# A change to a kernel

A Trainium2 kernel in Tile. Each change is traced through the code before it is run; then its result is given, and at the end why.

## The inputs

From the reference program:

~~~python
D_MODEL = 1024
BATCH = 1
SEQ = 512
DEPTH = 1
MIX_WIDTH = D_MODEL
SSM_WIDTH = MIX_WIDTH // 2
ATTN_WIDTH = MIX_WIDTH - SSM_WIDTH
SSM_GROUP = 16
SSM_GROUPS = SSM_WIDTH // SSM_GROUP
SSM_STATE = 64
HEAD_DIM = 64
N_HEADS = ATTN_WIDTH // HEAD_DIM
IDX_HEADS = 8
IDX_DIM = 64
TOPK_MAX = 256
QBLOCK = 32
NUM_BUCKETS = 32
MAX_DISTANCE = 128
EPS = 1e-6
DT_MIN = 1e-3
DT_MAX = 1e-1
SPLITS = (SSM_WIDTH, SSM_WIDTH, ATTN_WIDTH, ATTN_WIDTH, ATTN_WIDTH, ATTN_WIDTH,
          IDX_HEADS * IDX_DIM, IDX_DIM, IDX_HEADS)
IN_WIDTH = 2 * SSM_WIDTH + 4 * ATTN_WIDTH + IDX_HEADS * IDX_DIM + IDX_DIM + IDX_HEADS
kernel_name = "hybrid_s5_dsa_parallel_heads"
~~~

The reference program's inputs, by name, type and shape:

~~~text
x: float32 [1, 512, 1024]
c: float32 [1, 1024]
rel_bias: float32 [32, 8]
norm_g: float32 [1, 1024]
w_ada: float32 [1, 1024, 3072]
b_ada: float32 [1, 3072]
w_in: float32 [1, 1024, 3656]
q_gain: float32 [1, 64]
k_gain: float32 [1, 64]
a_re: float32 [1, 32, 64]
a_im: float32 [1, 32, 64]
log_dt: float32 [1, 32]
b_re: float32 [1, 32, 64, 16]
b_im: float32 [1, 32, 64, 16]
c_re: float32 [1, 32, 16, 64]
c_im: float32 [1, 32, 16, 64]
d_skip: float32 [1, 512]
w_glu: float32 [1, 512, 512]
b_glu: float32 [1, 512]
w_out: float32 [1, 1024, 1024]
~~~

## The kernel

This version passes the check below. Parts that the changes do not touch are left out, as marked.

~~~python
import bisect
import math
from contextlib import ExitStack
import numpy as np
import concourse.bass as bass
import concourse.tile as tile
from concourse import mybir
from concourse._compat import with_exitstack
F32 = mybir.dt.float32
F32R = mybir.dt.float32r
BF16 = mybir.dt.bfloat16
I32 = mybir.dt.int32
AF = mybir.ActivationFunctionType
ALU = mybir.AluOpType
AX = mybir.AxisListType
def _rearrange(arr, pattern, sizes):
    def parse(side):
        out, group = [], None
        for w in side.replace("(", " ( ").replace(")", " ) ").split():
            if w == "(":
                group = []
            elif w == ")":
# ... lines 23 to 29 left out
    left, right = (parse(s) for s in pattern.split("->"))
# ... lines 31 to 40 left out
class View:
    def __init__(self, base, arr, chain, dtype):
        self.base, self.arr, self.chain, self.dtype = base, arr, chain, dtype
    shape = property(lambda self: self.arr.shape)
    def _step(self, arr, fn, dtype=None):
        return View(self.base, arr, self.chain + (fn,), dtype or self.dtype)
    def __getitem__(self, key):
        return self._step(self.arr[key], lambda x: x[key])
    def rearrange(self, pattern, **sizes):
        return self._step(_rearrange(self.arr, pattern, sizes), lambda x: x.rearrange(pattern, **sizes))
    def unsqueeze(self, axis):
        return self._step(np.expand_dims(self.arr, axis), lambda x: x.unsqueeze(axis))
    def to_broadcast(self, shape):
        return self._step(np.broadcast_to(self.arr, shape), lambda x: x.to_broadcast(shape))
    def bitcast(self, dtype):
        return self._step(self.arr, lambda x: x.bitcast(dtype), dtype)
    def raw(self, shape, fn):
        return self._step(np.broadcast_to(np.int8(0), shape), fn)
    def real(self):
        x = self.base.made
        for fn in self.chain:
            x = fn(x)
        return x
class Tile(View):
    def __init__(self, plan, pool, name, shape, dtype):
        super().__init__(self, np.broadcast_to(np.int8(0), tuple(shape)), (), dtype)
        self.pool, self.name, self.made, self.slot = pool, name, None, None
        self.writer, self.readers, self.users = None, [], []
        self.left = 0
class Op:
    __slots__ = ("n", "ways", "reads", "writes", "deps", "succ", "stage", "prio", "wait", "ready", "need")
ACT_SETS = {AF.Silu: "silu", AF.Sin: "silu", AF.Sqrt: "sqrt", AF.Exp: "exp", AF.Tanh: "exp",
            AF.Gelu_apprx_tanh: "gelu"}
def _free(v):
    return int(np.prod(v.shape[1:])) if isinstance(v, View) else 1
def _cost(eng, method, args, kw):
    vs = [a for a in list(args) + list(kw.values()) if isinstance(a, View)]
    out = kw.get("out", args[0] if args else None)
    ps = any(v.base.pool == "psum" for v in vs)
    n = max(_free(v) for v in vs)
    if eng == "PE":
        if method == "transpose":
            return 0.84 * args[2].shape[1] + 1
        lhs, rhs = args[1], args[2]
# ... lines 85 to 96 left out
        if method in ("tensor_copy", "tensor_scalar", "tensor_scalar_mul") and not ps:
# ... lines 98 to 102 left out
    if eng == "POOL":
        if method == "memset":
            return 100 + 0.6 * n
        if method == "tensor_scalar":
            return 162 + 0.832 * n + 83 * any(isinstance(a, View) for a in args[2:])
        if method == "tensor_copy":
            return 150 + 3.3 * n
        if method in ("iota", "affine_select"):
            return 140 + 0.85 * n
        bc = any(0 in v.arr.strides[1:] and len(v.chain) > 0 and v.base.arr.size != v.arr.size for v in vs)
        return 148 + (2.1 if bc else 1.667) * n
    return 50
class Plan:
    LAT = 110
    LAT_PE = 170
    def __init__(self, slots, stages, window, keep):
        self.slots, self.stages, self.window, self.keep = slots, stages, window, keep
        self.ops, self.stage = [], None
        self.count = {}
    def tile(self, pool, name, shape, dtype=F32, early=False):
        t = Tile(self, pool, name, shape, dtype)
        t.early = early
        return t
    def record(self, ways):
        op = Op()
        op.n, op.ways, op.stage = len(self.ops), ways, self.stage
        eng, method, args, kw = ways[0]
        out = [args[0] if "out" not in kw else kw["out"]]
        if "accum_out" in kw:
            out.append(kw["accum_out"])
        if method == "tensor_tensor_reduce":
            out.append(args[7])
        w = []
        for v in out:
            if isinstance(v, View) and v.base not in w:
                w.append(v.base)
        r = []
        for v in list(args) + list(kw.values()):
            if isinstance(v, View) and not any(v is o for o in out) and v.base not in r:
                r.append(v.base)
        op.reads, op.writes, op.deps, op.succ = r, w, set(), []
        for t in r:
            if t.writer is None:
                raise ValueError(f"{t.name} is read before it is written")
            op.deps.add(t.writer)
        for t in w:
            if t.writer is not None:
                op.deps.add(t.writer)
            op.deps.update(t.readers)
            t.writer, t.readers = op.n, []
        for t in r:
            if t not in w:
                t.readers.append(op.n)
        for t in set(r) | set(w):
            t.users.append(op.n)
        op.deps.discard(op.n)
        self.count[op.stage] = self.count.get(op.stage, 0) + 1
        self.ops.append(op)
    def schedule(self):
        ops, seen, held = self.ops, {}, []
        for op in ops:
            t0, span = self.stages[op.stage]
            i = seen[op.stage] = seen.get(op.stage, -1) + 1
            op.prio = t0 + span * i / self.count[op.stage]
            op.wait, op.ready, op.need = len(op.deps), 0.0, []
            for d in op.deps:
                ops[d].succ.append(op.n)
        for op in ops:
            for t in op.writes:
                if t.users[0] == op.n and t.pool in self.slots:
                    t.left = len(t.users)
                    (held if t.early else op.need).append(t)
        engines = ("PE", "DVE", "ACT", "POOL", "SP")
        free = dict.fromkeys(engines, 0.0)
        hw = dma = 0.0
        slots = {p: [(0.0, s) for s in range(k)] for p, k in self.slots.items()}
        for t in held:
            t.slot = slots[t.pool].pop(0)[1]
        avail = {e: [] for e in engines}
        end, order, table = [0.0] * len(ops), [], None
        pending = sorted(range(len(ops)), key=lambda n: ops[n].prio)
        done, front = [False] * len(ops), 0
        def enter(op):
            for e, *_ in op.ways:
                avail[e].append(op)
        for op in ops:
            if not op.wait:
                enter(op)
        costs = {}
        want = {p: sorted(o.prio for o in ops for t in o.need if t.pool == p) for p in self.slots}
        while len(order) < len(ops):
            while done[pending[front]]:
                front += 1
            limit = ops[pending[front]].prio + self.window
            pick = None
            for e in engines:
                here = free[e]
                for op in avail[e]:
                    if op.need:
                        if op.prio > limit:
                            continue
                        r, ok = op.ready, True
                        for p in {t.pool for t in op.need}:
                            k = sum(t.pool == p for t in op.need)
                            ahead = min(self.keep[p], bisect.bisect_left(want[p], op.prio))
                            if len(slots[p]) < k + ahead:
                                ok = False
                                break
                            r = max(r, sorted(slots[p])[k - 1][0])
                        if not ok:
                            continue
                    else:
                        r = op.ready
                    start = max(r, here)
# ... lines 217 to 226 left out
                    if len(op.ways) > 1:
                        fin = {}
                        for w in op.ways:
                            c = costs.get((op.n, w[0]))
                            if c is None:
                                c = costs[op.n, w[0]] = _cost(*w)
                            fin[w[0]] = max(r, free[w[0]]) + c
                        if fin[e] > min(fin.values()) + 350:
                            continue
                    pick = (key, e, op, start)
            if pick is None:
                left = [o for o in ops if not done[o.n]]
                raise RuntimeError("no instruction can be placed: " + str(
                    [(o.n, o.stage, o.ways[0][1], [t.name for t in o.need]) for o in left[:12]])
                    + str({p: len(v) for p, v in slots.items()}))
            _, e, op, start = pick
            way = next(w for w in op.ways if w[0] == e)
            for t in op.need:
                del want[t.pool][bisect.bisect_left(want[t.pool], op.prio)]
                best = min(slots[t.pool])
                slots[t.pool].remove(best)
                t.slot = best[1]
            if e == "SP":
                v = next(a for a in list(way[2]) + list(way[3].values()) if isinstance(a, View))
                size = v.arr.size * (2 if v.dtype == BF16 else 4)
                hw = max(hw, start) + 450
                free[e] = start + 60
                dma = max(dma, hw + 900) + size / 335.0
                fin = dma + 900
            else:
                c = costs.get((op.n, e))
                if c is None:
                    c = _cost(*way)
                if e == "ACT":
# ... lines 261 to 271 left out
            for n in op.succ:
                o = ops[n]
                o.ready = max(o.ready, fin)
                o.wait -= 1
                if not o.wait:
                    enter(o)
            for t in set(op.reads) | set(op.writes):
# ... lines 279 to 284 left out
    def issue(self, order, engines, make):
        for op, (eng, method, args, kw) in order:
            for t in op.writes:
                if t.made is None:
                    t.made = make(t)
            val = lambda a: a.real() if isinstance(a, View) else a
            getattr(engines[eng], method)(*[val(a) for a in args], **{k: val(a) for k, a in kw.items()})
class Eng:
    def __init__(self, plan, name):
        self._plan, self._name = plan, name
    def __getattr__(self, method):
        return lambda *a, **k: self._plan.record([(self._name, method, a, k)])
SEQ, D = 512, 1024
NK = D // 128
HEADS, HD = 8, 64
EPS = 1e-6
MAGIC = 1.5 * 2.0 ** 23
BIG = 1e30
TWO_PI = 2.0 * math.pi
LN2_HI = 0.693359375
LN2_LO = -2.12194440e-4
SIN_SCALE = 6.283185
SLOTS = {"t2": 66, "raw": 4, "ws": 8, "w2": 4, "psum": 8, "m8": 8}
BYTES = {"t2": 2048, "raw": 4096, "ws": 4096, "w2": 2560, "m8": 32}
KEEP = {"t2": 10, "raw": 1, "ws": 2, "w2": 2, "psum": 2, "m8": 2}
WINDOW = 60.0
STAGES = {
# ... lines 312 to 325 left out
def _two_pi_parts():
    c1 = np.float32(6.28125)
    r = TWO_PI - float(c1)
    c2 = (np.array(r, np.float32).view(np.uint32) & np.uint32(0xFFFFE000)).view(np.float32)
    return float(c1), float(c2), float(np.float32(r - float(c2)))
def bucket_rows():
    dist = np.maximum(511 - np.arange(640), 0)
    big = 16 + (np.log(np.maximum(dist, 1).astype(np.float32) / np.float32(16))
                / np.float32(math.log(8)) * np.float32(16)).astype(np.int32)
    b = np.where(dist < 16, dist, np.minimum(big, 31))
    return (np.arange(32)[:, None] == b[None, :]).astype(np.float32)
def record(P, a, out):
    V, S, G, T, N = (Eng(P, e) for e in ("DVE", "ACT", "POOL", "PE", "SP"))
    def stage(name):
        P.stage = name
    def t2(name, dtype=F32, shape=(128, 512)):
        return P.tile("t2", name, shape, dtype)
    def bank(name):
        return P.tile("psum", name, (128, 512))
    def small(name, shape, dtype=F32):
        return P.tile("const", name, shape, dtype)
    def f(v):
        return v.bitcast(F32)
    def hi(dst, src, only="APV"):
        ways = [("ACT", "activation", (dst, src, AF.Copy), {}),
                ("POOL", "tensor_scalar", (dst, src, 1.0, 1.0), dict(op0=ALU.mult, op1=ALU.mult)),
                ("DVE", "tensor_copy", (dst, src), {})]
        P.record([w for w in ways if w[0][0].replace("D", "V") in only])
    def tt(op, dst, x, y, only="VP"):
        ways = [("DVE", "tensor_tensor", (dst, x, y), dict(op=op)), ("POOL", "tensor_tensor", (dst, x, y), dict(op=op))]
        P.record([w for w in ways if w[0][0].replace("D", "V") in only])
    def lo(dst, src, h):
        tt(ALU.subtract, dst, src, f(h))
    def evac(dst, src):
        P.record([("ACT", "activation", (dst, src, AF.Copy), {}), ("DVE", "tensor_copy", (dst, src), {})])
    def mm3(o, lh, ll, rh, rl, first, last):
        T.matmul(o, lh, rh, start=first, stop=False)
        T.matmul(o, lh, rl, start=False, stop=False)
        T.matmul(o, ll, rh, start=False, stop=last)
# ... lines 365 to 367 left out
    w_ada = a["w_ada"][0].rearrange("(k p) n -> p k n", p=128)
# ... lines 369 to 371 left out
    ident = small("ident", [128, 128])
    G.memset(ident, 1.0)
    G.affine_select(out=ident, in_=ident, pattern=[[1, 128]], compare_op=ALU.is_equal,
                    fill=0.0, base=0, channel_multiplier=-1)
# ... lines 376 to 380 left out
    pc = bank("pc")
    T.transpose(pc[:, 0:8], cs, ident[0:8, 0:8])
    cpad = small("cpad", [128, 8, 32])
    G.memset(cpad, 0.0)
    V.tensor_copy(cpad[:, :, 0], pc[:, 0:8])
    stage("x")
    xt = []
    for j in range(4):
        for hf in range(2):
            xj = t2(f"x{j}{hf}")
            N.dma_start(xj, xv[:, j, hf * 512:(hf + 1) * 512])
            xt.append(xj)
    ss = small("ss", [128, 8])
    for j in range(4):
        for hf in range(2):
            junk = t2("junk")
            S.activation(junk, xt[2 * j + hf], AF.Square, accum_out=ss[:, 2 * j + hf:2 * j + hf + 1])
    ms = small("ms", [128, 4])
    ssv = ss.rearrange("p (j h) -> p j h", h=2)
    V.tensor_add(ms, ssv[:, :, 0], ssv[:, :, 1])
    V.tensor_scalar(ms, ms, 1.0 / D, EPS, op0=ALU.mult, op1=ALU.add)
    def rsqrt(dst, src, shape, nm):
        r, t = small(nm + "_s", shape), small(nm + "_t", shape)
        S.activation(r, src, AF.Sqrt)
        V.reciprocal(dst, r)
        V.tensor_mul(t, dst, dst)
        V.tensor_mul(t, t, src)
        V.tensor_scalar(t, t, -0.5, 1.5, op0=ALU.mult, op1=ALU.add)
        V.tensor_mul(dst, dst, t)
    rstd = small("rstd", [128, 4])
    rsqrt(rstd, ms, [128, 4], "rs")
    for hf in range(2):
        for j in range(4):
            xj = xt[2 * j + hf]
            P.record([("DVE", "tensor_scalar", (xj, xj, rstd[:, j:j + 1], None), dict(op0=ALU.mult)),
                      ("POOL", "tensor_scalar", (xj, xj, rstd[:, j:j + 1], 1.0), dict(op0=ALU.mult, op1=ALU.mult)),
                      ("ACT", "activation", (xj, xj, AF.Copy), dict(scale=rstd[:, j:j + 1]))])
    stage("cols")
    stg = small("stg", [128, 128])
    ld2 = small("ld2", [48, 2])
    G.memset(stg, 0.0)
    N.dma_start(stg[48:72, :], a["b_ada"][0].rearrange("(r p) -> r p", p=128))
    N.dma_start(stg[72:80, :], a["norm_g"][0].rearrange("(r p) -> r p", p=128))
    N.dma_start(stg[80:84, :], a["b_glu"][0].rearrange("(r p) -> r p", p=128))
    N.dma_start(stg[0:16, :], a["a_re"][0].rearrange("(m h) p -> m (h p)", h=2))
    N.dma_start(stg[16:32, :], a["a_im"][0].rearrange("(m h) p -> m (h p)", h=2))
    N.dma_start(ld2[32:48, :], a["log_dt"][0].rearrange("(m h) -> m h", h=2))
    for r in range(4):
        N.dma_start(stg[84:100, 32 * r:32 * r + 32], a["d_skip"][0].rearrange("(m c) -> m c", c=32))
    for r, nm in ((100, "q_gain"), (101, "k_gain")):
        for h in range(2):
            N.dma_start(stg[r:r + 1, h * 64:(h + 1) * 64], a[nm])
    V.tensor_copy(stg[32:48, :].rearrange("m (h p) -> m h p", h=2),
                  ld2[32:48, :].unsqueeze(2).to_broadcast([16, 2, 64]))
    pst = bank("pst")
    T.transpose(pst[:, 0:128], stg, ident)
    pcol = small("pcol", [128, 104])
    V.tensor_copy(pcol, pst[:, 0:104])
    ar, ai, ldt = pcol[:, 0:16], pcol[:, 16:32], pcol[:, 32:48]
    b_sh, b_sc, gcol = pcol[:, 48:56], pcol[:, 56:64], pcol[:, 72:80]
    bglu, dsk = pcol[:, 80:84], pcol[:, 84:100]
    gains = small("gains", [128, 2])
    V.tensor_scalar_mul(gains[:, 0:1], pcol[:, 100:101], -0.125)
    V.tensor_copy(gains[:, 1:2], pcol[:, 101:102])
    hbglu = small("hbglu", [128, 4])
    V.tensor_scalar_mul(hbglu, bglu, 0.5)
    stage("mod0")
    hT_hi, hT_lo = [], []
    p_idx = [P.tile("psum", f"pi{o}", (128, 512), early=True) for o in range(5)]
    for b, (k0, nk) in enumerate(((0, 1), (1, 1), (2, 2), (4, 2), (6, 2))):
        stage(f"mod{b}")
        w = 128 * nk
        pm = bank("pm")
        for kk in range(0, NK, 2 // nk):
            wa = t2("wa", shape=(128, 2 // nk, 2, w))
            for e in range(2 // nk):
                N.dma_start(wa[:, e], w_ada[:, kk + e, 0:2048].rearrange("p (s n) -> p s n", s=2)
                            [:, :, 128 * k0:128 * k0 + w])
            for e in range(2 // nk):
                g = (kk + e) % 4
                T.matmul(pm[32 * g:32 * g + 32, 0:2 * w], cpad[:, kk + e, :],
                         wa[:, e].rearrange("p s n -> p (s n)"), start=(kk + e < 4), stop=(kk + e >= 4))
        rr = t2("modrow", shape=(128, 2 * w))
        evac(rr, pm[:, 0:2 * w])
        pmt = bank("pmt")
        for i in range(2 * nk):
            T.transpose(pmt[:, i * 128:(i + 1) * 128], rr[:, i * 128:(i + 1) * 128], ident)
        m4 = small(f"m4{b}", [128, 2, nk])
        V.tensor_reduce(m4, pmt[:, 0:2 * w].rearrange("p (s i g r) -> p s i g r", s=2, g=4, r=32)[:, :, :, :, 0],
                        axis=AX.X, op=ALU.add)
        Ac, Bc = small(f"Ac{b}", [128, nk]), small(f"Bc{b}", [128, nk])
        V.tensor_add(Bc, m4[:, 0], b_sh[:, k0:k0 + nk])
        V.tensor_add(Ac, m4[:, 1], b_sc[:, k0:k0 + nk])
        V.scalar_tensor_tensor(Ac, Ac, 1.0, gcol[:, k0:k0 + nk], op0=ALU.add, op1=ALU.mult)
        for k in range(k0, k0 + nk):
# ... lines 476 to 486 left out
            wr = P.tile("raw", "wr", [128, 584], F32)
            N.dma_start(wr, w_in[:, k, 3072:3656])
            wh, wl = P.tile("ws", "wh", [128, 584], F32R), P.tile("ws", "wl", [128, 584], F32R)
# ... lines 490 to 505 left out
    G.affine_select(out=causal, in_=causal, pattern=[[-1, 128]], compare_op=ALU.is_ge,
                    fill=-BIG, base=0, channel_multiplier=1)
# ... lines 508 to 517 left out
    G.iota(nrow, pattern=[[1, 128]], base=0, channel_multiplier=0, allow_small_or_imprecise_dtypes=True)
# ... lines 519 to 523 left out
    serial = [0]
    def st(shape=(128, 16), dtype=F32):
        serial[0] += 1
        return small(f"st{serial[0]}", shape, dtype)
    def exp_exact(src):
        k, r, q, e = st(), st(), st(), st(dtype=I32)
        V.tensor_scalar(k, src, 1.0 / math.log(2.0), MAGIC, op0=ALU.mult, op1=ALU.add)
        V.tensor_scalar(k, k, MAGIC, None, op0=ALU.subtract)
# ... lines 532 to 536 left out
        V.tensor_scalar(q, q, 1.0, None, op0=ALU.add)
# ... lines 538 to 542 left out
    are = st()
# ... lines 544 to 548 left out
    V.tensor_scalar(kq, kq, MAGIC, None, op0=ALU.subtract)
# ... lines 550 to 561 left out
    def cmul(orr, oi, xr, xi, yr, yi, shape):
        t1, t3 = st(shape), st(shape)
        V.tensor_mul(t1, xi, yi)
        V.tensor_mul(orr, xr, yr)
        V.tensor_sub(orr, orr, t1)
        V.tensor_mul(t3, xi, yr)
        V.tensor_mul(oi, xr, yi)
        V.tensor_add(oi, oi, t3)
# ... lines 570 to 591 left out
    V.tensor_scalar(tq, f4, MAGIC, MAGIC, op0=ALU.add, op1=ALU.subtract)
    V.tensor_sub(f4, f4, tq)
    Bm, Cm = [], []
    for nm in ("b_re", "b_im"):
        bt = t2(nm + "_t", shape=(128, 16, 16))
        N.dma_start(bt, a[nm][0].rearrange("(m h) p c -> (h p) m c", h=2))
        Bm.append(bt)
    for nm in ("c_re", "c_im"):
        cl = t2(nm + "_l", shape=(128, 4, 64))
        N.dma_start(cl, a[nm][0].rearrange("(r g) c p -> (g c) r p", r=4))
        pcm = bank("pcm")
        cd = t2("cd", shape=(128, 4, 2, 64))
        V.tensor_copy(cd, cl.unsqueeze(2).to_broadcast([128, 4, 2, 64]))
        for r in range(4):
            T.transpose(pcm[:, r * 128:(r + 1) * 128], cd[:, r].rearrange("p a b -> p (a b)"), ident)
        ct = small(nm + "_t", [128, 16, 16])
        pv_ = pcm.rearrange("p (m h c) -> p m h c", h=2, c=16)
        for h in range(2):
            evac(ct[64 * h:64 * h + 64], pv_[64 * h:64 * h + 64, :, h, :])
        Cm.append(ct)
    def bc(col):
        return col.unsqueeze(2).to_broadcast([128, 16, 16])
    Bbr, Bbi, tb = st((128, 16, 16)), st((128, 16, 16)), t2("tb", shape=(128, 16, 16))
    V.tensor_mul(Bbr, Bm[0], bc(cfr))
# ... lines 616 to 621 left out
    HALVES = [(slice(64 * h, 64 * h + 64), slice(16 * h, 16 * h + 16)) for h in range(2)]
    def cprod(Xr, Xi, q, nd, nm, dst, neg):
        sh = [128, 4, nd, 16]
        xr = Xr[:, 4 * q:4 * q + 4].unsqueeze(2).to_broadcast(sh)
        xi = Xi[:, 4 * q:4 * q + 4].unsqueeze(2).to_broadcast(sh)
        pr_ = Pr[:, 0:nd, 4 * q:4 * q + 4].rearrange("p d m -> p m d").unsqueeze(3).to_broadcast(sh)
        pi_ = Pi[:, 0:nd, 4 * q:4 * q + 4].rearrange("p d m -> p m d").unsqueeze(3).to_broadcast(sh)
        o = [t2(nm + f"o{e}", shape=(128, 4, nd, 16)) for e in range(2)]
        t = [t2(nm + f"t{e}", shape=(128, 4, nd, 16)) for e in range(2)]
        for e in range(2):
            G.memset(dst[e], 0.0)
        tt(ALU.mult, o[0], xr, pr_)
        tt(ALU.mult, t[0], xi, pi_)
        tt(ALU.mult, o[1], xi, pr_)
        tt(ALU.mult, t[1], xr, pi_)
        for p_, c_ in HALVES:
            tt(ALU.subtract, dst[0][p_, :, :, c_], o[0][p_], t[0][p_])
            if neg:
                V.scalar_tensor_tensor(dst[1][p_, :, :, c_], o[1][p_], -1.0, t[1][p_],
                                       op0=ALU.mult, op1=ALU.subtract)
            else:
                tt(ALU.add, dst[1][p_, :, :, c_], o[1][p_], t[1][p_])
    Q = (128, 4, 128)
    def tables(q):
        stage(f"tab{q}")
        xa, xk = t2("xa", shape=Q), t2("xk", shape=Q)
        tt(ALU.mult, xa, f4[:, 4 * q:4 * q + 4].unsqueeze(2).to_broadcast(list(Q)),
           nrow.unsqueeze(1).to_broadcast(list(Q)))
        V.tensor_scalar(xk, xa, MAGIC, MAGIC, op0=ALU.add, op1=ALU.subtract)
        tt(ALU.subtract, xa, xa, xk)
        s_, c_ = t2(f"sin{q}", shape=Q), t2(f"cos{q}", shape=Q)
        S.activation(s_, xa, AF.Sin, scale=SIN_SCALE)
        S.activation(xk, xa, AF.Abs)
        S.activation(c_, xk, AF.Sin, scale=-SIN_SCALE, bias=hpi)
        CS[q] = (c_, s_)
        pw_ = [t2(f"padw{e}", shape=(128, 4, 4, 32)) for e in range(2)]
        cprod(Bbr, Bbi, q, 4, "bw", pw_, False)
        for e in range(2):
            pt_ = bank("ptw")
            for m in range(4):
                T.transpose(pt_[:, m * 128:(m + 1) * 128], pw_[e][:, m].rearrange("p d c -> p (d c)"), ident)
            W1[q, e] = t2(f"w1_{e}{q}")
            evac(W1[q, e], pt_)
        w2 = [P.tile("w2", f"w2_{e}{q}", [128, 4, 5, 32]) for e in range(2)]
        cprod(Cm[0], Cm[1], q, 5, "cw", w2, True)
        W2[q] = w2
        bb = [t2(f"bb{e}", shape=(128, 4, 4, 32)) for e in range(2)]
        for e, src in ((0, Bbr), (1, Bbi)):
            G.memset(bb[e], 0.0)
            for p_, c_ in HALVES:
                hi(bb[e][p_, :, :, c_], src[p_, 4 * q:4 * q + 4].unsqueeze(2).to_broadcast([64, 4, 4, 16]), "AV")
        pK = bank("pK")
        for m in range(4):
            o = pK[:, m * 128:(m + 1) * 128]
            for e in range(2):
                T.matmul(o, bb[e][:, m].rearrange("p j c -> p (j c)"),
                         w2[e][:, m, 0:4].rearrange("p d c -> p (d c)"), start=(e == 0), stop=(e == 1))
        Tt = t2(f"T{q}", shape=Q)
        G.memset(Tt, 0.0)
# ... lines 681 to 683 left out
            evac(Tt[r, :, (3 - jj) * 32:128], pKv[r, :, 0:(jj + 1) * 32])
        for m in range(4):
            V.scalar_tensor_tensor(Tt[:, m], flip, dsk[:, 4 * q + m:4 * q + m + 1], Tt[:, m],
                                   op0=ALU.mult, op1=ALU.add)
        TT[q] = Tt
    stage("idx")
    KH, KL = t2("KH", F32R), t2("KL", F32R)
    pk = p_idx[4]
    for h in range(2):
        evac(KH[64 * h:64 * h + 64], pk[0:64])
    for h in range(2):
        V.tensor_sub(KL[64 * h:64 * h + 64], pk[0:64], f(KH[0:64]))
    wix = t2("wix")
    S.activation(wix[64:72], pk[64:72], AF.Copy, scale=float(np.float32(8) ** -0.5))
    pw = bank("pw")
    wcol = small("wcol", [128, 4, 8])
    for i in range(1, 4):
        T.transpose(pw[:, i * 8:(i + 1) * 8], wix[64:72, i * 128:(i + 1) * 128], ident[64:72, 64:72])
    V.tensor_copy(wcol[:, 1:4], pw[:, 8:32].rearrange("p (i h) -> p i h", h=8))
    qix = []
    for o in range(4):
        s0, s1, src = t2(f"qi{o}_0", F32R), t2(f"qi{o}_1", F32R), p_idx[o]
        evac(s0[0:64], src[0:64])
        evac(s1[64:128], src[64:128])
        V.tensor_sub(s0[64:128], src[0:64], f(s0[0:64]))
        V.tensor_sub(s1[0:64], src[64:128], f(s1[64:128]))
        qix += [s0, s1]
    stage("rel")
    acc = {}
    for ti in range(1, 4):
        W = 128 * (ti + 1)
        acc[ti] = t2(f"acc{ti}")
        for h in range(HEADS):
            pr = bank("pr")
            T.matmul(pr[:, :W], qix[h][:, ti * 128:(ti + 1) * 128], KH[:, :W], start=True, stop=False)
            T.matmul(pr[:, :W], qix[h][:, ti * 128:(ti + 1) * 128], KL[:, :W], start=False, stop=True)
            rl = t2("rl")
# ... lines 721 to 730 left out
    for r in range(16):
        for ti in range(1, 4):
            W = 128 * (ti + 1)
            if r == 0:
                work[ti] = t2(f"work{ti}")
            m8 = P.tile("m8", "m8", [128, 8], F32)
            src = acc[ti] if r == 0 else work[ti]
            V.max(m8, src[:, :W])
            V.match_replace(work[ti][:, :W], m8, src[:, :W], -3e38)
    for ti in range(1, 4):
        W = 128 * (ti + 1)
        masks[ti] = small(f"mask{ti}", [128, W], BF16)
        V.tensor_scalar(masks[ti], work[ti][:, :W], -2e38, BIG, op0=ALU.is_gt, op1=ALU.mult)
    def block(cols):
        us = []
        for u in range(2):
            wr = P.tile("raw", "wr4", [128, 4, 2, 128], F32)
            if cols[1] == cols[0] + 128:
                N.dma_start(wr.rearrange("p k s n -> p k (s n)"), w_in[:, 4 * u:4 * u + 4, cols[0]:cols[0] + 256])
            else:
                for s_, c0 in enumerate(cols):
                    N.dma_start(wr[:, :, s_, :], w_in[:, 4 * u:4 * u + 4, c0:c0 + 128])
            wh, wl = P.tile("ws", "wh4", [128, 4, 2, 128], F32R), P.tile("ws", "wl4", [128, 4, 2, 128], F32R)
            hi(wh, wr)
            lo(wl, wr, wh)
            us.append((wh, wl))
        return us
    def proj_ch(cols, done):
        us = block(cols)
        for s_ in range(2):
            p = bank("pp")
            for k in range(NK):
                wh, wl = us[k // 4]
                mm3(p, wh[:, k % 4, s_, :], wl[:, k % 4, s_, :], hT_hi[k], hT_lo[k], k == 0, k == NK - 1)
            done(s_, p)
    def proj_tok(c0, pairs, lhs, done):
        us = block((c0, c0 + 128))
        for b_, pair in enumerate(pairs):
            p = bank("pt")
            for e, j in enumerate(pair):
                for k in range(NK):
                    wh, wl = us[k // 4]
                    mm3(p[:, e * 256:(e + 1) * 256], lhs(hT_hi[k], j), lhs(hT_lo[k], j),
                        wh[:, k % 4].rearrange("p s n -> p (s n)"), wl[:, k % 4].rearrange("p s n -> p (s n)"),
                        k == 0, k == NK - 1)
            done(b_, p)
    UQ, zt_q = {}, {}
    def u_half(hf):
        stage(f"u{hf}")
        for q in (2 * hf, 2 * hf + 1):
            UQ[q] = t2(f"ur{q}", shape=(128, 4, 4, 32))
        def done(b_, p):
            for e in range(2):
                evac(UQ[2 * hf + e][:, :, 2 * b_:2 * b_ + 2, :],
                     p.rearrange("n (j q m c) -> n q m j c", j=2, q=2, m=4)[:, e])
        proj_tok(256 * hf, ((3, 2), (1, 0)), lambda h, j: h[:, j::4], done)
    def ssm_quad(q):
        stage(f"ssm{q}")
        pu = bank("pu")
        for m in range(4):
            T.transpose(pu[:, m * 128:(m + 1) * 128], UQ[q][:, m].rearrange("p a b -> p (a b)"), ident)
        U = t2("U", shape=Q)
        evac(U.rearrange("p a b -> p (a b)"), pu)
# ... lines 794 to 825 left out
        py = bank("py")
# ... lines 827 to 842 left out
    def qk_proj(i):
        stage(f"qk{i}")
        def done(s_, p):
            t, sq = t2(f"qk{i}{s_}"), t2("sq")
            evac(t, p)
            S.activation(sq, p, AF.Square)
            T.matmul(psq[32 * i:32 * i + 32, :], blk[:, s_, :], sq, start=(s_ == 0), stop=(s_ == 1))
            qk[i, s_] = t
        proj_ch((1024 + 128 * i, 1536 + 128 * i), done)
    v_t = {}
    def v_half(hf):
        stage(f"v{hf}")
        def done(b_, p):
            v_t[hf, b_] = t2(f"v{hf}{b_}")
            evac(v_t[hf, b_], p)
        proj_tok(2048 + 256 * hf, ((0, 1), (2, 3)), lambda h, i: h[:, i * 128:(i + 1) * 128], done)
    msq, rqk = small("msq", [128, 4, 4, 4]), small("rqk", [128, 4, 4, 4])
    def norms():
        stage("norm")
        nsq = t2("nsq")
        V.tensor_scalar(nsq, psq, 1.0 / HD, EPS, op0=ALU.mult, op1=ALU.add)
        pn = bank("pn")
        for ti in range(4):
            T.transpose(pn[:, ti * 128:(ti + 1) * 128], nsq[:, ti * 128:(ti + 1) * 128], ident)
        V.tensor_copy(msq, pn.rearrange("p (t i r) -> p t i r", t=4, i=4)[:, :, :, 0:4])
        rsqrt(rqk, msq, [128, 4, 4, 4], "rq")
    bd, bskew = P.tile("dram", "bd", [8, 640]), P.tile("dram", "bskew", [8, 128 * 385])
    def bias_rows():
        stage("bias")
        oh, oh2, rb = t2("oh", shape=(32, 512)), t2("oh2", shape=(32, 128)), small("rb", [32, 8])
        N.dma_start(oh, a["bucket"][:, 0:512])
        N.dma_start(oh2, a["bucket"][:, 512:640])
        N.dma_start(rb, a["rel_bias"])
        pb, pb2 = bank("pb"), bank("pb2")
        T.matmul(pb[0:8, :], rb, oh, start=True, stop=True)
        T.matmul(pb2[0:8, 0:128], rb, oh2, start=True, stop=True)
        brow, brow2 = t2("brow", shape=(8, 512)), t2("brow2", shape=(8, 128))
        V.tensor_scalar_mul(brow, pb[0:8, :], -1.0)
        V.tensor_scalar_mul(brow2, pb2[0:8, 0:128], -1.0)
        N.dma_start(bd[:, 0:512], brow)
        N.dma_start(bd[:, 512:640], brow2)
        N.dma_start(bskew.rearrange("h (p n) -> h p n", n=385)[:, :, 0:384],
                    bd.raw((8, 128, 384), lambda t: bass.AP(tensor=t.tensor, offset=t.offset + 256,
                                                            ap=[[640, 8], [0, 128], [1, 384]])))
    szt = {}
    def z_proj(n, c0):
        stage(f"z{n}")
        def done(s_, p):
            szt[c0 + 128 * s_] = t2(f"sz{c0}{s_}")
            S.activation(szt[c0 + 128 * s_], p, AF.Silu)
        proj_ch((c0, c0 + 128), done)
    y_hi, y_lo = [None] * 8, [None] * 8
    po_, sums_ = {}, {}
    def split_y(kt, y):
        y_hi[kt], y_lo[kt] = t2(f"yh{kt}", F32R), t2(f"yl{kt}", F32R)
        hi(y_hi[kt], y)
        lo(y_lo[kt], y, y_hi[kt])
    def attention(i):
        stage(f"at{i}")
        qs, ks_, nrm = [None, None], [None, None], []
        for s_ in range(2):
            pbx = bank("pbx")
            for ti in range(4):
                for h in range(2):
                    T.matmul(pbx[64 * h:64 * h + 64, ti * 128:(ti + 1) * 128],
                             rqk[:, ti, i, 2 * s_ + h:2 * s_ + h + 1].to_broadcast([128, 64]), ident,
                             start=True, stop=True)
            t = qk[i, s_]
            V.scalar_tensor_tensor(t, t, gains[:, s_:s_ + 1], pbx, op0=ALU.mult, op1=ALU.mult)
            nrm.append(t)
        qn, kn = nrm
        kl = t2("kl", F32R)
        for h in range(2):
            r = slice(64 * h, 64 * h + 64)
            o = slice(64 - 64 * h, 128 - 64 * h)
            qs[h], ks_[h] = t2(f"qs{h}", F32R), t2(f"ks{h}", F32R)
            hi(qs[h][r], qn[r])
            lo(qs[h][o], qn[r], qs[h][r])
            hi(ks_[h][r], kn[r])
            hi(ks_[h][o], kn[r])
        for h in range(2):
            r = slice(64 * h, 64 * h + 64)
            lo(kl[r], kn[r], ks_[h][r])
        Gt = []
        for h in range(2):
            g, hd = t2(f"G{h}"), 2 * i + h
            N.dma_start(g[:, 0:256], bd.raw((128, 256), lambda t, hd=hd: bass.AP(
                tensor=t.tensor, offset=t.offset + hd * 640, ap=[[0, 128], [1, 256]])))
            N.dma_start(g[:, 256:512], bskew.raw((128, 256), lambda t, hd=hd: bass.AP(
                tensor=t.tensor, offset=t.offset + hd * 128 * 385 + 127, ap=[[384, 128], [1, 256]])))
            Gt.append(g)
        sums, po = small(f"sums{i}", [128, 4, 2]), bank("po")
        for ti in range(4):
            W = 128 * (ti + 1)
            ts_ = slice(ti * 128, ti * 128 + 128)
            for h in range(2):
                r, hd = slice(64 * h, 64 * h + 64), 2 * i + h
                pl = bank("pl")
                T.matmul(pl[:, :W], qs[h][:, ts_], ks_[h][:, :W], start=True, stop=False)
                T.matmul(pl[:, :W], qs[h][r, ts_], kl[r, :W], start=False, stop=False)
                T.matmul(pl[:, :W], identb, masks[ti][:, :W], start=False, stop=True)
                lg, nm = t2("lg"), P.tile("m8", "nm", [128, 1], F32)
# ... lines 945 to 973 left out
    def unit2(src, c0, u):
        wr = P.tile("raw", "wr2", [128, 2, 512], F32)
        N.dma_start(wr, src[:, 2 * u:2 * u + 2, c0:c0 + 512])
        wh, wl = P.tile("ws", "wh2", [128, 2, 512], F32R), P.tile("ws", "wl2", [128, 2, 512], F32R)
        hi(wh, wr)
        lo(wl, wr, wh)
        return wh, wl
# ... lines 981 to 1002 left out
    def gate_rows():
        stage("gate")
        for hf in range(2):
# ... lines 1006 to 1008 left out
            for kk in range(NK):
                if kk % 2 == 0:
                    wa = P.tile("raw", "wag", [128, 2, 512], F32)
# ... lines 1012 to 1058 left out
def hybrid_kernel(ctx: ExitStack, tc, a, out, taps=None):
    nc = tc.nc
    P = Plan(SLOTS, STAGES, WINDOW, KEEP)
    record(P, a, out)
    order = P.schedule()
    const = ctx.enter_context(tc.tile_pool(name="const", bufs=1))
    slot = ctx.enter_context(tc.tile_pool(name="slot", bufs=1))
    psum = ctx.enter_context(tc.tile_pool(name="psum", bufs=1, space=bass.MemoryType.PSUM))
    dram = ctx.enter_context(tc.tile_pool(name="dram", bufs=1, space=bass.MemoryType.DRAM))
    ctx.enter_context(tc.manual_schedule())
    made = [0]
    def make(t):
        made[0] += 1
        name = f"{t.name}_{made[0]}"
        if t.pool in ("const", "dram"):
            return {"const": const, "dram": dram}[t.pool].tile(list(t.arr.shape), t.dtype, name=name)
        return (psum if t.pool == "psum" else slot).tile(list(t.arr.shape), t.dtype, name=name,
                                                         tag=f"{t.pool}{t.slot}")
    P.issue(order, {"DVE": nc.vector, "ACT": nc.scalar, "POOL": nc.gpsimd, "PE": nc.tensor, "SP": nc.sync}, make)
    return P
_INS = ["x", "c", "rel_bias", "norm_g", "w_ada", "b_ada", "w_in", "q_gain", "k_gain", "a_re", "a_im",
        "log_dt", "b_re", "b_im", "c_re", "c_im", "d_skip", "w_glu", "b_glu", "w_out"]
_OUTS = [((1, 512, 1024), "float32")]
def kernel(**inputs):
# ... lines 1083 to 1086 left out
    for name in _INS + ["bucket"]:
        v = bucket_rows() if name == "bucket" else np.ascontiguousarray(inputs[name])
        arrays[f"in_{name}_dram"] = v
        aps[name] = nc.dram_tensor(f"in_{name}_dram", v.shape, mybir.dt.from_np(v.dtype),
                                   kind="ExternalInput").ap()
    outs = [nc.dram_tensor(f"out_{i}_dram", s, mybir.dt.from_np(np.dtype(d)), kind="ExternalOutput").ap()
# ... lines 1093 to 1098 left out
~~~

## The check

Each version is built for the chip and then run in the instruction-level simulator with its race detector on. The run must end, and the outputs must be finite and agree with the reference within bounds. A version can fail by a data race, a semaphore race, a deadlock, NaN or inf, wrong values, a read of memory that it has not written, or a refusal by the build. The simulator fills memory that was never written with NaN and refuses most reads of bytes that still belong to an earlier tile. Tile gives a tile its slot at its first write; tiles of one tag take their slots in the order in which the code first writes them, while other ready work may be reordered; a deadlock over slots is found when the kernel is built.

## Change 1, to the kernel above

~~~diff
--- before.py
+++ after.py
@@ -65,8 +65,8 @@
     def __init__(self, plan, pool, name, shape, dtype):
         super().__init__(self, np.broadcast_to(np.int8(0), tuple(shape)), (), dtype)
         self.pool, self.name, self.made, self.slot = pool, name, None, None
-        self.writer, self.readers, self.users = None, [], []
-        self.left = 0
+        self.writers, self.base_writer, self.readers, self.users = [], None, [], []
+        self.left, self.parts = 0, False
 class Op:
     __slots__ = ("n", "ways", "reads", "writes", "deps", "succ", "stage", "prio", "wait", "ready", "need")
 ACT_SETS = {AF.Silu: "silu", AF.Sin: "silu", AF.Sqrt: "sqrt", AF.Exp: "exp", AF.Tanh: "exp",
@@ -119,9 +119,9 @@
         self.slots, self.stages, self.window, self.keep = slots, stages, window, keep
         self.ops, self.stage = [], None
         self.count = {}
-    def tile(self, pool, name, shape, dtype=F32, early=False):
+    def tile(self, pool, name, shape, dtype=F32, early=False, parts=False):
         t = Tile(self, pool, name, shape, dtype)
-        t.early = early
+        t.early, t.parts = early, parts
         return t
     def record(self, ways):
         op = Op()
@@ -142,14 +142,19 @@
                 r.append(v.base)
         op.reads, op.writes, op.deps, op.succ = r, w, set(), []
         for t in r:
-            if t.writer is None:
+            if t.base_writer is None and not t.writers:
                 raise ValueError(f"{t.name} is read before it is written")
-            op.deps.add(t.writer)
+            op.deps.update(t.writers)
+            op.deps.add(t.base_writer)
         for t in w:
-            if t.writer is not None:
-                op.deps.add(t.writer)
+            op.deps.add(t.base_writer)
             op.deps.update(t.readers)
-            t.writer, t.readers = op.n, []
+            if t.parts and t not in r and method != "memset":
+                t.writers.append(op.n)
+            else:
+                op.deps.update(t.writers)
+                t.writers, t.base_writer, t.readers = [], op.n, []
+        op.deps.discard(None)
         for t in r:
             if t not in w:
                 t.readers.append(op.n)
@@ -338,12 +343,12 @@
     V, S, G, T, N = (Eng(P, e) for e in ("DVE", "ACT", "POOL", "PE", "SP"))
     def stage(name):
         P.stage = name
-    def t2(name, dtype=F32, shape=(128, 512)):
-        return P.tile("t2", name, shape, dtype)
+    def t2(name, dtype=F32, shape=(128, 512), parts=False):
+        return P.tile("t2", name, shape, dtype, parts=parts)
     def bank(name):
         return P.tile("psum", name, (128, 512))
-    def small(name, shape, dtype=F32):
-        return P.tile("const", name, shape, dtype)
+    def small(name, shape, dtype=F32, parts=False):
+        return P.tile("const", name, shape, dtype, parts=parts)
     def f(v):
         return v.bitcast(F32)
     def hi(dst, src, only="APV"):
@@ -390,7 +395,7 @@
             xj = t2(f"x{j}{hf}")
             N.dma_start(xj, xv[:, j, hf * 512:(hf + 1) * 512])
             xt.append(xj)
-    ss = small("ss", [128, 8])
+    ss = small("ss", [128, 8], parts=True)
     for j in range(4):
         for hf in range(2):
             junk = t2("junk")
@@ -416,26 +421,25 @@
                       ("POOL", "tensor_scalar", (xj, xj, rstd[:, j:j + 1], 1.0), dict(op0=ALU.mult, op1=ALU.mult)),
                       ("ACT", "activation", (xj, xj, AF.Copy), dict(scale=rstd[:, j:j + 1]))])
     stage("cols")
-    stg = small("stg", [128, 128])
+    stg = small("stg", [102, 128], parts=True)
     ld2 = small("ld2", [48, 2])
-    G.memset(stg, 0.0)
     N.dma_start(stg[48:72, :], a["b_ada"][0].rearrange("(r p) -> r p", p=128))
     N.dma_start(stg[72:80, :], a["norm_g"][0].rearrange("(r p) -> r p", p=128))
-    N.dma_start(stg[80:84, :], a["b_glu"][0].rearrange("(r p) -> r p", p=128))
+    N.dma_start(ld2[32:48, :], a["log_dt"][0].rearrange("(m h) -> m h", h=2))
     N.dma_start(stg[0:16, :], a["a_re"][0].rearrange("(m h) p -> m (h p)", h=2))
     N.dma_start(stg[16:32, :], a["a_im"][0].rearrange("(m h) p -> m (h p)", h=2))
-    N.dma_start(ld2[32:48, :], a["log_dt"][0].rearrange("(m h) -> m h", h=2))
-    for r in range(4):
-        N.dma_start(stg[84:100, 32 * r:32 * r + 32], a["d_skip"][0].rearrange("(m c) -> m c", c=32))
+    N.dma_start(stg[80:84, :], a["b_glu"][0].rearrange("(r p) -> r p", p=128))
+    N.dma_start(stg[84:100, :].rearrange("m (r c) -> m r c", r=4),
+                a["d_skip"][0].rearrange("(m c) -> m c", c=32).unsqueeze(1).to_broadcast([16, 4, 32]))
     for r, nm in ((100, "q_gain"), (101, "k_gain")):
-        for h in range(2):
-            N.dma_start(stg[r:r + 1, h * 64:(h + 1) * 64], a[nm])
+        N.dma_start(stg[r:r + 1, :].rearrange("o (h c) -> o h c", h=2),
+                    a[nm].unsqueeze(1).to_broadcast([1, 2, 64]))
     V.tensor_copy(stg[32:48, :].rearrange("m (h p) -> m h p", h=2),
                   ld2[32:48, :].unsqueeze(2).to_broadcast([16, 2, 64]))
     pst = bank("pst")
-    T.transpose(pst[:, 0:128], stg, ident)
-    pcol = small("pcol", [128, 104])
-    V.tensor_copy(pcol, pst[:, 0:104])
+    T.transpose(pst[:, 0:102], stg, ident[0:102, 0:102])
+    pcol = small("pcol", [128, 102])
+    V.tensor_copy(pcol, pst[:, 0:102])
     ar, ai, ldt = pcol[:, 0:16], pcol[:, 16:32], pcol[:, 32:48]
     b_sh, b_sc, gcol = pcol[:, 48:56], pcol[:, 56:64], pcol[:, 72:80]
     bglu, dsk = pcol[:, 80:84], pcol[:, 84:100]
@@ -453,9 +457,8 @@
         pm = bank("pm")
         for kk in range(0, NK, 2 // nk):
             wa = t2("wa", shape=(128, 2 // nk, 2, w))
-            for e in range(2 // nk):
-                N.dma_start(wa[:, e], w_ada[:, kk + e, 0:2048].rearrange("p (s n) -> p s n", s=2)
-                            [:, :, 128 * k0:128 * k0 + w])
+            N.dma_start(wa, w_ada[:, kk:kk + 2 // nk, 0:2048].rearrange("p k (s n) -> p k s n", s=2)
+                        [:, :, :, 128 * k0:128 * k0 + w])
             for e in range(2 // nk):
                 g = (kk + e) % 4
                 T.matmul(pm[32 * g:32 * g + 32, 0:2 * w], cpad[:, kk + e, :],
@@ -604,7 +607,7 @@
         V.tensor_copy(cd, cl.unsqueeze(2).to_broadcast([128, 4, 2, 64]))
         for r in range(4):
             T.transpose(pcm[:, r * 128:(r + 1) * 128], cd[:, r].rearrange("p a b -> p (a b)"), ident)
-        ct = small(nm + "_t", [128, 16, 16])
+        ct = small(nm + "_t", [128, 16, 16], parts=True)
         pv_ = pcm.rearrange("p (m h c) -> p m h c", h=2, c=16)
         for h in range(2):
             evac(ct[64 * h:64 * h + 64], pv_[64 * h:64 * h + 64, :, h, :])
@@ -654,7 +657,7 @@
         S.activation(xk, xa, AF.Abs)
         S.activation(c_, xk, AF.Sin, scale=-SIN_SCALE, bias=hpi)
         CS[q] = (c_, s_)
-        pw_ = [t2(f"padw{e}", shape=(128, 4, 4, 32)) for e in range(2)]
+        pw_ = [t2(f"padw{e}", shape=(128, 4, 4, 32), parts=True) for e in range(2)]
         cprod(Bbr, Bbi, q, 4, "bw", pw_, False)
         for e in range(2):
             pt_ = bank("ptw")
@@ -662,10 +665,10 @@
                 T.transpose(pt_[:, m * 128:(m + 1) * 128], pw_[e][:, m].rearrange("p d c -> p (d c)"), ident)
             W1[q, e] = t2(f"w1_{e}{q}")
             evac(W1[q, e], pt_)
-        w2 = [P.tile("w2", f"w2_{e}{q}", [128, 4, 5, 32]) for e in range(2)]
+        w2 = [P.tile("w2", f"w2_{e}{q}", [128, 4, 5, 32], parts=True) for e in range(2)]
         cprod(Cm[0], Cm[1], q, 5, "cw", w2, True)
         W2[q] = w2
-        bb = [t2(f"bb{e}", shape=(128, 4, 4, 32)) for e in range(2)]
+        bb = [t2(f"bb{e}", shape=(128, 4, 4, 32), parts=True) for e in range(2)]
         for e, src in ((0, Bbr), (1, Bbi)):
             G.memset(bb[e], 0.0)
             for p_, c_ in HALVES:
@@ -687,7 +690,7 @@
                                    op0=ALU.mult, op1=ALU.add)
         TT[q] = Tt
     stage("idx")
-    KH, KL = t2("KH", F32R), t2("KL", F32R)
+    KH, KL = t2("KH", F32R, parts=True), t2("KL", F32R, parts=True)
     pk = p_idx[4]
     for h in range(2):
         evac(KH[64 * h:64 * h + 64], pk[0:64])
@@ -702,7 +705,7 @@
     V.tensor_copy(wcol[:, 1:4], pw[:, 8:32].rearrange("p (i h) -> p i h", h=8))
     qix = []
     for o in range(4):
-        s0, s1, src = t2(f"qi{o}_0", F32R), t2(f"qi{o}_1", F32R), p_idx[o]
+        s0, s1, src = t2(f"qi{o}_0", F32R, parts=True), t2(f"qi{o}_1", F32R, parts=True), p_idx[o]
         evac(s0[0:64], src[0:64])
         evac(s1[64:128], src[64:128])
         V.tensor_sub(s0[64:128], src[0:64], f(s0[0:64]))
@@ -744,7 +747,7 @@
     def block(cols):
         us = []
         for u in range(2):
-            wr = P.tile("raw", "wr4", [128, 4, 2, 128], F32)
+            wr = P.tile("raw", "wr4", [128, 4, 2, 128], F32, parts=True)
             if cols[1] == cols[0] + 128:
                 N.dma_start(wr.rearrange("p k s n -> p k (s n)"), w_in[:, 4 * u:4 * u + 4, cols[0]:cols[0] + 256])
             else:
@@ -778,7 +781,7 @@
     def u_half(hf):
         stage(f"u{hf}")
         for q in (2 * hf, 2 * hf + 1):
-            UQ[q] = t2(f"ur{q}", shape=(128, 4, 4, 32))
+            UQ[q] = t2(f"ur{q}", shape=(128, 4, 4, 32), parts=True)
         def done(b_, p):
             for e in range(2):
                 evac(UQ[2 * hf + e][:, :, 2 * b_:2 * b_ + 2, :],
@@ -866,7 +869,7 @@
             T.transpose(pn[:, ti * 128:(ti + 1) * 128], nsq[:, ti * 128:(ti + 1) * 128], ident)
         V.tensor_copy(msq, pn.rearrange("p (t i r) -> p t i r", t=4, i=4)[:, :, :, 0:4])
         rsqrt(rqk, msq, [128, 4, 4, 4], "rq")
-    bd, bskew = P.tile("dram", "bd", [8, 640]), P.tile("dram", "bskew", [8, 128 * 385])
+    bd, bskew = P.tile("dram", "bd", [8, 640], parts=True), P.tile("dram", "bskew", [8, 128 * 385])
     def bias_rows():
         stage("bias")
         oh, oh2, rb = t2("oh", shape=(32, 512)), t2("oh2", shape=(32, 128)), small("rb", [32, 8])
@@ -911,11 +914,11 @@
             V.scalar_tensor_tensor(t, t, gains[:, s_:s_ + 1], pbx, op0=ALU.mult, op1=ALU.mult)
             nrm.append(t)
         qn, kn = nrm
-        kl = t2("kl", F32R)
+        kl = t2("kl", F32R, parts=True)
         for h in range(2):
             r = slice(64 * h, 64 * h + 64)
             o = slice(64 - 64 * h, 128 - 64 * h)
-            qs[h], ks_[h] = t2(f"qs{h}", F32R), t2(f"ks{h}", F32R)
+            qs[h], ks_[h] = t2(f"qs{h}", F32R, parts=True), t2(f"ks{h}", F32R, parts=True)
             hi(qs[h][r], qn[r])
             lo(qs[h][o], qn[r], qs[h][r])
             hi(ks_[h][r], kn[r])
@@ -925,7 +928,7 @@
             lo(kl[r], kn[r], ks_[h][r])
         Gt = []
         for h in range(2):
-            g, hd = t2(f"G{h}"), 2 * i + h
+            g, hd = t2(f"G{h}", parts=True), 2 * i + h
             N.dma_start(g[:, 0:256], bd.raw((128, 256), lambda t, hd=hd: bass.AP(
                 tensor=t.tensor, offset=t.offset + hd * 640, ap=[[0, 128], [1, 256]])))
             N.dma_start(g[:, 256:512], bskew.raw((128, 256), lambda t, hd=hd: bass.AP(
~~~

### Trace

1. Hunks in order.
 - `Tile`: `writer` becomes `writers` and `base_writer`; a `parts` flag is added.
 - `Plan.record`: a write to a `parts` tile that neither reads that tile nor is a memset depends only on `base_writer` and `readers`.
 - `t2`, `small`: pass `parts` through.
 - `ss`: `parts`, const pool.
 - `stg`: 102 rows, memset removed, DMAs reordered and merged through broadcasts; transpose to `pst[:, 0:102]`; `pcol` has 102 columns.
 - `wa`: one DMA in place of a loop over `e`.
 - `ct`, `padw`, `w2`, `bb`: `parts`.
 - `KH`, `KL`, `qi{o}_0/1`: `parts`, pool t2.
 - `wr4`: `parts`, pool raw (4 slots of 4096 bytes).
 - `ur{q}`, `bd`, `kl`, `qs`, `ks`, `G`: `parts`.

2. `stg` without its memset: who writes rows 0 to 101? `a_re` writes 0–15, `a_im` 16–31, the copy from `ld2` 32–47, `b_ada` 48–71, `norm_g` 72–79, `b_glu` 80–83, `d_skip` 84–99, and the gains write 100 and 101. Every row has all 128 columns: 4 × 32 for `d_skip`, 2 × 64 for each gain. The copy starts at partition 32 on both sides. The transpose reads exactly [102,128] against `ident[0:102, 0:102]` and fills 102 columns, which `pcol` copies. The highest column used is 101. Its dependencies are `op.deps.update(t.writers)`, so all the parts come first. No unwritten byte is read.

3. Broadcast sources: `d_skip` goes [16,32] to [16,1,32] to [16,4,32], matching `m (r c) -> m r c`. A gain goes [1,64] to [1,2,64]. A repeated DMA source is allowed; each destination element is named once. Shapes agree.

4. The merged `wa` DMA: for `nk`=1, the destination is [128,2,2,128] and the source `p k s n` has four dims that do not merge, since k steps 128 rows and s steps 1024 elements. For `nk`=2 the k dim is 1. The element mapping equals the old loop's. Whether the builder accepts four dims in one DMA is not settled by the printed lines, and the Trainium skill does not say; this remains a build risk.

5. Do unordered parts overlap? In `cprod`, the memset takes the else branch and becomes `base_writer`; the halves write partitions 0–63 columns 0–15 and partitions 64–127 columns 16–31. For `qi`, `V.tensor_sub(s0[64:128], src[0:64], f(s0[0:64]))` reads its own tile, so `t not in r` is false and it collects all writers. `lo(qs[h][o], qn[r], qs[h][r])` does likewise. `ks` halves, `ur` halves by `b_`, `bd` 0–511 and 512–639, and `G` 0–255 and 256–511 are disjoint. The bytes are sound, and Tile still tracks the emitted accesses.

6. Which operation gives a part tile its slot? In `schedule`, `if t.users[0] == op.n and t.pool in self.slots:` puts the tile in `op.need` of the first recorded writer only. `t.slot = best[1]` runs only when that operation is picked. Previously the second writer depended on the first through `op.deps.add(t.writer)`. Is that order still there? For a tile without a memset, `base_writer` is None and is discarded, and `readers` is empty. The second writer has no edge to the first.

7. Trace `wr4` for `qk_proj(0)`: `cols` = (1024, 1536), and 1536 ≠ 1152, so the else branch records two DMAs per `u`. DMA s=0 is `users[0]` and has `need` = [wr4]. DMA s=1 writes `wr[:, :, 1, :]`; its source `w_in` is a kernel input, not a tile with a writer. Its `deps` is empty, so `op.wait` is 0, it enters `avail["SP"]` before the first pick, and `ready` is 0.0. Four calls times two units give eight such DMAs.

8. Is such a DMA held back? `if op.prio > limit: continue` and the free-slot test both sit inside `if op.need:`. The s=1 DMA skips them and takes `r = op.ready`. Its partner s=0 must be within 60 of the front and find one raw slot beyond those kept. Raw has four slots, shared with the `mod` and `block` loads. So once SP's needy loads are blocked, the s=1 DMAs remain as placeable SP work with start equal to SP's free time. The key lines 217–226 are left out; the printed tests contain nothing that makes s=1 follow s=0.

9. What follows when s=1 is placed first? At `issue`, `t.made is None`, so `make(t)` runs with its order-list position. Slots are read after scheduling ends: `order = P.schedule()` returns before `P.issue`. By then s=0 has also been picked and `t.slot` holds a number. This corrects the thought that the tag would be `rawNone`: the tag is the slot s=0 later received.

10. Take that slot, say raw slot 2. The plan granted it at the pick of s=0, after the previous occupants' last users. But s=1 stands earlier in the order, and `make` and the first write happen there. Tile X, still to come as an occupant of slot 2 in the plan, is now made after wr4. Tag `raw2` has bufs=1, so X's first write waits for the release of wr4, which needs wr4's `hi` and `lo` readers; these need DMA s=0. In the order, s=0 comes after X, because the plan gave slot 2 to s=0 only when X was finished.

11. Follow the queue. SP carries s=1(wr4), then X's load, then s=0(wr4). X's load waits for wr4's release; wr4's readers wait for s=0; s=0 is behind X's load on the same in-order SP queue, and `manual_schedule` keeps the given order. That is a cycle. If wr4 is instead made while the present occupant is live, with that occupant's later operations behind it on SP, the same kind of wait closes. Early s=1 placement with an occupant in between is sufficient.

12. Other places: the second `evac` of `KH`, and the pair `s0`/`s1`, have the same hole, but depend on `p_idx` and become ready with their partners. The second `G` DMA waits for `bskew`, not its first. They add chances. `ss` and `stg` are const tiles without slots, and `ur` parts come from successive banks.

13. Weighing: partition and byte coverage hold. The main fault is that removing the writer-to-writer edge frees a second writer from the operation that owns the slot; with `qk` loads ready at time zero and four raw slots reused by many loads, an occupant in between is very likely, and the slot cycle is found at the build. The four-dim `wa` DMA is the competing refusal. The forecast is a deadlock over slots.

Verdict before the run: it deadlocks (chance of passing: 10 in 100).

### Result

The version deadlocked.

~~~text
DeadlockException: Deadlock detected!
Tile wr4_71_228 (needed by I-229, InstDMACopy from kernel.py::296) is waiting for a slot of tag 'raw2' of pool 'slot' (bufs=1); all of that tag's slots are held by wr4_69_224.
If the tiles on a line above must be live at the same time, raise bufs= for their tag or give some of them another tag.
  line 1097, in kernel: with tile.TileContext(nc) as tc:
~~~

## Trying a fix

Steps 6 to 11 found this fault. The load I-229 of `wr4_71_228` asks for the one slot of `raw2`, held by `wr4_69_224`. A repair must place the slot's owner first, without waiting for its end; one edge in `Plan.record` serves every `parts` tile.

~~~diff
--- before.py
+++ after.py
@@ -119,5 +119,5 @@
         self.slots, self.stages, self.window, self.keep = slots, stages, window, keep
         self.ops, self.stage = [], None
-        self.count = {}
+        self.count, self.soft = {}, set()
     def tile(self, pool, name, shape, dtype=F32, early=False, parts=False):
         t = Tile(self, pool, name, shape, dtype)
@@ -151,4 +151,7 @@
             op.deps.update(t.readers)
             if t.parts and t not in r and method != "memset":
+                if t.base_writer is None and t.writers and t.writers[0] not in op.deps:
+                    op.deps.add(t.writers[0])
+                    self.soft.add((t.writers[0], op.n))
                 t.writers.append(op.n)
             else:
@@ -277,5 +280,5 @@
             for n in op.succ:
                 o = ops[n]
-                o.ready = max(o.ready, fin)
+                o.ready = max(o.ready, start if (op.n, n) in self.soft else fin)
                 o.wait -= 1
                 if not o.wait:
~~~

A later part now enters `avail` only after the first writer has been picked and holds the slot, so `make` runs at the planned place and a `raw` slot's former tile is already finished. Readers still depend on all parts. The left-out lines likely append operations in pick order; if they do otherwise, a deadlock may remain. The four-dim `wa` DMA passed the calls before the deadlock report, but a later refusal is possible. Chance of passing: 83 in 100.

The patched version was refused by the build.

~~~text
ValueError: Unable to balance aps with more than 3 dims for APs wa_19_109 and in_w_ada_dram with shapes [128, 4, 1, 128] and [128, 2, 2, 128]; aps [[512, 128], [128, 4], [1, 1], [1, 128]] and [[3072, 128], [393216, 2], [1024, 2], [1, 128]]
  Generated at kernel.py:299
  line 1100, in kernel: with tile.TileContext(nc) as tc:
~~~

### A second try, on top of the first

The slot deadlock is no longer reported; a refusal that it hid now shows, the risk of step 4. The message gives `wa_19_109` as [[512, 128], [128, 4], [1, 1], [1, 128]] and `in_w_ada_dram` as [[3072, 128], [393216, 2], [1024, 2], [1, 128]]. With `nk` = 1, k steps 128 rows of 3072, which is 393216, and s steps 1024, so partition, k, s and column cannot merge into three dims. The line `N.dma_start(wa, ...)` of the change is the fault. A repair needs at most three dims per DMA: one DMA per `e` gives partition, s and column, and for `nk` = 2 it remains a single DMA. The two pieces are disjoint, so `wa` can be a `parts` tile. The merged `stg` loads have three source dims and stay.

~~~diff
--- before.py
+++ after.py
@@ -460,7 +460,8 @@
         pm = bank("pm")
         for kk in range(0, NK, 2 // nk):
-            wa = t2("wa", shape=(128, 2 // nk, 2, w))
-            N.dma_start(wa, w_ada[:, kk:kk + 2 // nk, 0:2048].rearrange("p k (s n) -> p k s n", s=2)
-                        [:, :, :, 128 * k0:128 * k0 + w])
+            wa = t2("wa", shape=(128, 2 // nk, 2, w), parts=True)
+            for e in range(2 // nk):
+                N.dma_start(wa[:, e], w_ada[:, kk + e, 0:2048].rearrange("p (s n) -> p s n", s=2)
+                            [:, :, 128 * k0:128 * k0 + w])
             for e in range(2 // nk):
                 g = (kk + e) % 4
~~~

Each `wa` DMA has the three-dim form that the passing kernel used. The second piece follows the slot's owner through the `soft` edge, and the matmuls depend on both writers, so no unwritten byte is read. The eight extra DMAs of the two `nk` = 1 blocks shift the plan, which could bring out a slot conflict in left-out lines. The broadcast loads into `stg` may not yet have been balanced when the build stopped; their three dims should be accepted. Chance of passing: 85 in 100.

The patched version passed the check.

With the first patch alone the deadlock was no longer reported, and the one hunk of the second patch, on top of it, ended the refusal; the patched version was not run on a chip. The deadlock is cured, not hidden. The merged `wa` load is given up where `nk` = 1. "must place the slot's owner first" is too strong: whichever part is placed first could take the slot. The edge also binds `ss`, `stg`, `ct` and `bd`, which have no slot. The forecast guessed at pick order in left-out lines.

## Why change 1 failed

In the emitted order, no operation may write a tile before the point at which the plan grants its slot. Unless a tile is `early`, `schedule` grants its slot only when `t.users[0]` is picked; before the change `op.deps.add(t.writer)` kept every later write behind it.

The second rule is the build's: it cannot balance a DMA whose two sides need more than three dims. The loop over `e` kept each `wa` load within that.

On a chip. The build stops while the instructions are being ordered, so no program exists and nothing reaches a chip.

The trace in hindsight. Steps 6 to 8 decided it: the second `wr4` DMA has no edge to the slot owner and meets no slot test. Step 12 is false for `s0` and `s1`: the second write of each is a `V.tensor_sub` that reads its own tile, so, as step 5 says, it depends on the first write and has no such hole. Step 12 leaves out `KL`, `kl` and `ks`, whose second writes do have it; so do the parts of `ur`, since successive banks alone give no edge between the two writes. Step 8 went past the left-out key lines, the eight DMAs of step 7 rest on left-out `qk_proj` calls, and step 11 assumed how `manual_schedule` keeps order. Step 4's doubt proved right for `nk` = 1: once the deadlock was gone, the build refused the merged `wa` DMA. The hole that step 12 rightly names for `KH` and `G` is closed by the same edge in the patched version.

To carry over. When a change to a hand-made scheduler drops the edge between two writers of one tile, check that no writer can be placed before the tile's slot is granted; here only the first recorded writer took the slot, and the second could be placed ahead of it.
